# A change to a kernel

A Trainium2 kernel in Tile. Each change is traced through the code before it is run; then its result is given, and at the end why.

## The inputs

From the reference program:

~~~python
D_MODEL = 1024
BATCH = 1
SEQ = 512
DEPTH = 1
D_CONV = 512
CONV_K = 3
N_HEADS = 8
HEAD_DIM = 64
D_ATTN = N_HEADS * HEAD_DIM
N_IDX_HEADS = 8
IDX_DIM = 64
TOPK_MAX = 256
Q_BLOCK = 128
N_BUCKETS = 32
MAX_EXACT = 16
MAX_DISTANCE = 128
D_FF = -(-8 * D_MODEL // (3 * 256)) * 256
EPS = 1e-6
PROJ_SIZES = (
    D_CONV, D_CONV, D_CONV,
    D_ATTN, HEAD_DIM, HEAD_DIM,
    N_IDX_HEADS * IDX_DIM, IDX_DIM,
    N_IDX_HEADS,
    D_MODEL, D_MODEL,
)
N_PROJ = int(sum(PROJ_SIZES))
PROJ_SPLITS = [int(v) for v in np.cumsum(PROJ_SIZES)[:-1]]
QK_NOPE_DIM = 64
QK_ROPE_DIM = 32
V_HEAD_DIM = 64
Q_LORA_RANK = 384
KV_LORA_RANK = 256
ROPE_BASE = 10000.0
QK_DIM = QK_NOPE_DIM + QK_ROPE_DIM
ATTN_WIDTH = N_HEADS * V_HEAD_DIM
CONV_CHANNELS = 512
CONV_KERNEL = 31
N_GROUPS = 4
EXPERTS_PER_GROUP = 8
TOP_K_IN_GROUP = 2
D_EXPERT = 128
SPLIT_POINTS = tuple(int(v) for v in np.cumsum([Q_LORA_RANK, KV_LORA_RANK, QK_ROPE_DIM, 2 * CONV_CHANNELS]))
def setup_inputs(seed=0):
    out = dict(first_inputs(seed))
    for name, value in second_inputs(seed + 1).items():
        if name != "x":
            out[name + "_2"] = value
    return out
def setup_inputs(seed=0):
    import zlib
    import numpy as np
    out = dict(_drawn_inputs(seed))
    spreads = {}
    factors = {'b_gate': 8.0,
     'g_ffn': 3.578,
     'ada_b_2': 3.328,
     'norm1_g_2': 8.0,
     'norm2_g_2': 5.184,
     'q_norm_g_2': 8.0,
     'kv_norm_g_2': 8.0,
     'conv_b_2': 8.0,
     'conv_ln_g_2': 8.0,
     'conv_ln_b_2': 8.0,
     'router_group_b_2': 8.0,
     'router_expert_b_2': 7.902,
     'final_norm_g_2': 2.764}
    for name, (base, spread) in spreads.items():
        noise = np.random.default_rng([zlib.crc32(name.encode()), seed]).standard_normal(out[name].shape)
        drawn = base * np.exp(spread * noise) if base else spread * noise
        out[name] = __import__('jax').numpy.asarray(drawn.astype(out[name].dtype))
    for name, factor in factors.items():
        out[name] = (out[name] * factor).astype(out[name].dtype)
    return out
~~~

## The kernel

This version passes the check below. Parts that the changes do not touch are left out, as marked.

~~~python
import math
from contextlib import ExitStack
from itertools import chain
import numpy as np
import concourse.bass as bass
import concourse.tile as tile
from concourse import mybir
F32 = mybir.dt.float32
F32R = mybir.dt.float32r
I32 = mybir.dt.int32
ACT = mybir.ActivationFunctionType
ALU = mybir.AluOpType
AX = mybir.AxisListType
PSUM = bass.MemoryType.PSUM
P = 128
S = 512
D = 1024
NB = 4
DB = 8
EPS = 1e-6
NEG = -1e30
FB = 22
NG = 16 + 8
NL = 4
TAP = (0, 4, 6, 8, 8, 8, 8, 8)
LNK = 1
LNQ = 1
XD = 3
GK = 5
GQ = 4
UQ = {}
TAG = 6
GV = 3
LNG = ()
GCN = 11
GLA = (3, 0, 0, 0, 0, 0, 0, 0)
CO = (0, 0, 1, 1, 1, 1, 1, 1)
HIN = 1
PV1 = ()
PV2 = (0, 2)
NB_ = 33
NT_ = 7
NC_ = 35
HO2 = 1
HO1 = 0
NP2 = (0, 2)
HON = "ho"
STA = 1
GB1 = (1, 1, 1, 1, 1, 1, 1, 1, 0, 0)
NGA = 4
SC = (4, 4, 99, 4)
TOP = 3
GA1 = (0, 0, 0, 1, 0, 1, 0, 1, 1, 0)
NW = 9
NX = 9
NR = 12
NM = 7
NQ = 3
AHEAD = 2
FUR = 10
XQ = 2
FLY = 3
ADA = (0,0,0,0,0,0,4,4), 16
EXA = (0, 0, 3, 3)
EXP = (3, 0, 0, 3, 3, 3, 3, 0)
BF16 = mybir.dt.bfloat16
def tile_blocks(W, cols, K, mc):
    W = W[:, cols]
    M = W.shape[1] // P
    return np.ascontiguousarray(
        W.reshape(K, P, M // mc, mc, P).transpose(2, 1, 3, 0, 4))
def fcol(v):
    return np.ascontiguousarray(v.reshape(-1, P).T)
def rel_bucket_np(n):
    n = np.maximum(n, 0)
    large = 16 + (np.log(np.maximum(n, 1).astype(np.float32) / np.float32(16))
                  / np.float32(math.log(8)) * np.float32(16)).astype(np.int32)
    return np.where(n < 16, n, np.minimum(large, 31))
V1 = {}
_o = 0
for _n, _w in [("g_mix", 8), ("b_gate", 16), ("conv_w", 12), ("g_ffn", 8), ("g_final", 8)]:
    V1[_n] = _o
    _o += _w
NV1 = _o
V2 = {}
_o = 0
for _n, _w in [("norm1_g", 8), ("norm2_g", 8), ("q_norm_g", 3), ("kv_norm_g", 2), ("conv_w", 124),
               ("conv_b", 4), ("ln_g", 4), ("ln_b", 4), ("c", 8), ("ada_b", 48), ("g_fin", 8)]:
    V2[_n] = _o
    _o += _w
NV2 = _o
def arrays(i):
    a = {}
    cat = np.concatenate
    a["xT"] = np.ascontiguousarray(i["x"][0].T.reshape(DB, P, S).transpose(1, 0, 2))
    W = i["w_in"][0]
    r = np.arange
    idx = cat([r(2688, 2752), r(2688, 2752), r(2176, 2688), r(2048, 2112),
               r(2048, 2112), r(1536, 2048)])
    a["w_qk"] = tile_blocks(W, idx, DB, 1)
# ... lines 101 to 122 left out
    W = i["w_in_2"][0]
# ... lines 124 to 154 left out
    a["pos"] = np.ascontiguousarray(pos)
    a["posc"] = np.ascontiguousarray(pos.reshape(NB, P).T)
    cw = i["conv_w_2"][0]
    a["vec2"] = cat([fcol(i["norm1_g_2"][0]), fcol(i["norm2_g_2"][0]), fcol(i["q_norm_g_2"][0]),
                     fcol(i["kv_norm_g_2"][0]),
                     np.ascontiguousarray(cw.T.reshape(4, P, 31).transpose(1, 0, 2)).reshape(P, 124),
                     fcol(i["conv_b_2"][0]), fcol(i["conv_ln_g_2"][0]), fcol(i["conv_ln_b_2"][0]),
                     fcol(i["c_2"][0]), fcol(i["ada_b_2"][0]), fcol(i["final_norm_g_2"])], 1)
    cst = np.zeros((P, 896), np.float32)
    cst[:, :128] = np.eye(P)
    cst[:, 128:256] = 1.0 / D
    cst[:, 256:384] = r(P)[:, None] < r(P)[None, :]
    cst[:, 768:896] = np.where(r(P)[None, :] <= r(P)[:, None], 0.0, NEG)
    a["cst"] = cst
    mc = np.zeros((P, 264), np.float32)
    mc[:, 0:8] = 8.0 - r(8)
    mc[:, 8:40] = 128.0 * (r(32) // 16 * 8 + r(32) % 8) + 64.0 * (r(32) // 8 % 2)
    mc[:, 40:72] = 2048.0 - 64.0 - mc[:, 8:40]
    mc[:, 72:88] = r(16)
    mc[:, 88:112] = r(NG)
    mc[:, 112:240] = r(P)
    mc[:, 240:264] = np.stack([r(P)[:, None] + 0 * r(8), r(P)[:, None] * 0 + r(8) % NB, np.ones((P, 8))],
                              2).reshape(P, 24)
    a["moec"] = mc
    inv = (np.float32(10000.0) ** (-r(0, 32, 2, dtype=np.float32) / np.float32(32))).astype(np.float32)
    rc = np.zeros((P, 4), np.float32)
    rc[64:, 0] = np.tile(inv, 4)
    rc[64:96, 1] = 0.25
    rc[64:96, 2] = np.float32(math.pi / 2)
    rc[64:, 3] = 1.0
    rc[96:112, 3] = -1.0
    a["rc"] = rc
    oh = np.zeros((32, 640), np.float32)
    d = 511 - r(640)
    oh[rel_bucket_np(d), r(640)] = 1.0
    a["oh"] = oh
    return a
def build(tc, A, out, taps=None):
    nc = tc.nc
    ctx = ExitStack()
    E = ctx.enter_context
    kpool = E(tc.tile_pool(name="kp", bufs=1))
    dram = E(tc.tile_pool(name="dr", bufs=1, space=bass.MemoryType.DRAM))
    wpool = E(tc.tile_pool(name="w", bufs=1))
    psp = E(tc.tile_pool(name="ps", bufs=1, space=PSUM))
    lpool_cm = tc.tile_pool(name="l", bufs=1, side="right")
    lpool = lpool_cm.__enter__()
    epool_cm = tc.tile_pool(name="e", bufs=1)
    epool = epool_cm.__enter__()
    V, G = nc.vector, nc.gpsimd
    TT, STT, TS = V.tensor_tensor, V.scalar_tensor_tensor, V.tensor_scalar
    act = nc.scalar.activation
    mm = nc.tensor.matmul
    keep = tc.keep_in_program_order
    BUFS = {"b": NB_, "t": NT_, "c": NC_}
    LATE = {"h", "x", "ah", "v", "cc", "m2"}
    EARLY = {"xg", "q", "sc", "mk", "cv", "e", "p", "mA", "hid", "rt", "yc", "lat", "qn", "kn", "kp", "k", "u", "qa", "ka", "q2", "cm", "vv", "im", "ho"}
    late = []
    def blk(name, dt=F32):
        if late:
            return late[0].tile([P, S], dt, tag="t", bufs=3, name=name)
        pool, tag = (lpool, "b") if name in LATE else (epool, "c") if name in EARLY else (lpool, "t")
        return pool.tile([P, S], dt, tag=tag, bufs=BUFS[tag], name=name)
    def psum(tag, name=None):
        return psp.tile([P, S], F32, tag=tag, bufs={"mm": 3, "lg": 2, "tp": 2, "po": 1}[tag],
                        name="p" + (name or tag))
    def raw_tile(name="raw", dt=F32):
        return wpool.tile([P, D], dt, tag="w", bufs=NW, name=name)
    def f(t):
        return t.bitcast(F32)
    def const(name, shape, dt=F32, src=None):
        t = kpool.tile(list(shape), dt, name=name)
        nc.sync.dma_start(t, A[name] if src is None else src)
        return t
    vec = const("vec1", (P, NV1))
    cst = kpool.tile([P, 384], F32, name="cst")
    ident, ones = cst[:, 0:128], cst[:, 128:256]
    one1 = kpool.tile([P, P], F32, name="one1")
    G.memset(one1, 1.0)
    def vcol(n, j, w=1):
        o = V1[n] + j
        return vec[:, o:o + w]
    def vcol2(n, j, w=1):
        o = V2[n] + j
        return vec2[:, o:o + w]
    def split(v, hi, lo, scale=None, eng=None):
        if scale is None:
            act(hi, v, ACT.Copy)
            (eng or V).tensor_tensor(lo, v, f(hi), ALU.subtract)
        else:
            act(hi, v, ACT.Copy, scale=scale)
            STT(lo, v, scale, f(hi), ALU.mult, ALU.subtract)
    def pair_of(name):
        return blk(name, F32R), blk(name, F32R)
    def spill(t):
        d = dram.tile([P, S], F32, name="spill%d" % len(spills))
        spills.append(d)
        nc.sync.dma_start(d, t)
        return d
    spills = []
    def fetch(d, name):
        t = blk(name)
        nc.sync.dma_start(t, d)
        return t
    def wload(src, n):
        raw = raw_tile()
        nc.sync.dma_start(raw[:, :n], src)
        return raw
    def wsplit(raw, n, eng=None):
        wh, wl = raw_tile("wh", F32R), raw_tile("wl", F32R)
        act(wh[:, :n], raw[:, :n], ACT.Copy)
        (eng or G).tensor_tensor(wl[:, :n], raw[:, :n], f(wh[:, :n]), ALU.subtract)
        return wh, wl
    def mm3(ps, wh, wl, o, K, xs, M=P, first=True, last=True):
        n = 3 * K
        j = 0
        for w, i in ((wh, 0), (wh, 1), (wl, 0)):
            for k in range(K):
                mm(ps, w[:, o + k * M:o + (k + 1) * M], xs[k][i],
                   start=(first and j == 0), stop=(last and j == n - 1))
                j += 1
    def dense(name, K, xs, evac, src=None, m0=0, lead=0, eng=None, raws=None,
              loaded=None):
        src = A[name] if src is None else src
        C, _, mc = src.shape[:3]
        c0 = lead // mc
        if lead:
            ws, pss = [], []
            for c in range(c0):
                raw = raws[c] if raws else wload(src[c].rearrange("p m k c -> p (m k c)"), mc * K * P)
                if loaded:
                    loaded(c, raw)
                w = wsplit(raw, mc * K * P, eng)
                for j in range(mc):
                    ws.append((*w, j * K * P))
                    pss.append(psum("mm", name))
            yield
            for k in range(K):
                for (wh, wl, o), ps in zip(ws, pss):
                    o += k * P
                    mm(ps, wh[:, o:o + P], xs[k][0], start=(k == 0), stop=False)
                    mm(ps, wh[:, o:o + P], xs[k][1], start=False, stop=False)
                    mm(ps, wl[:, o:o + P], xs[k][0], start=False, stop=(k == K - 1))
            yield
            for m, ps in enumerate(pss):
                evac(m0 + m, ps)
                yield
        for c in range(c0, C):
            w = src[c].rearrange("p m k c -> p (m k c)")
            if K <= DB:
                raw = wload(w, mc * K * P)
                if loaded:
                    loaded(c, raw)
                wh, wl = wsplit(raw, mc * K * P)
                for j in range(mc):
                    ps = psum("mm", name)
                    mm3(ps, wh, wl, j * K * P, K, xs)
                    evac(m0 + c * mc + j, ps)
                    yield
            else:
                ps = psum("mm", name)
                for k0, k1 in ((0, 6), (6, K)):
                    n = (k1 - k0) * P
                    wh, wl = wsplit(wload(w[:, k0 * P:k1 * P], n), n)
                    mm3(ps, wh, wl, 0, k1 - k0, xs[k0:k1], first=(k0 == 0), last=(k1 == K))
                evac(m0 + c, ps)
                yield
    def go(g, between=None):
        for i, _ in enumerate(g):
            if between:
                between(i)
    def rsqrt4(v, new, out=None):
        u, y = new(), new()
        TS(y.bitcast(I32), v.bitcast(I32), -0.5, float(0x5F3759DF), ALU.mult, ALU.add)
        for n in range(3):
            TT(u, v, y, ALU.mult)
            STT(u, u, -0.5, y, ALU.mult, ALU.mult)
            STT(y if n < 2 or out is None else out, u, 1.5, y, ALU.add, ALU.mult)
        return y if out is None else out
    def four(name="r4"):
        return kpool.tile([P, NB], F32, tag="r4", bufs=12, name=name)
    def spread(r4, out=None):
        dg = blk("s")
        ps = psum("tp", "spread")
        for b in range(NB):
            o = slice(b * P, (b + 1) * P)
            TS(dg[:, o], ident, r4[:, b:b + 1], None, ALU.mult)
            mm(ps[:, o], one1, dg[:, o])
        out = blk("s") if out is None else out
        act(out, ps, ACT.Copy)
        return out
    def rstd_of(ms, scale=1.0, out=None):
        a = four()
        TS(a, ms[:, :NB], scale, EPS, ALU.mult, ALU.add)
        return spread(rsqrt4(a, four), out)
    class Ssq:
        def __init__(self, eng=None):
            self.acc, self.eng = None, eng or V
        def add(self, t, scale=1.0):
            if self.acc is None:
                self.acc = blk("acc")
                act(self.acc, t, ACT.Square, scale=scale)
            else:
                sq = blk("sq")
                act(sq, t, ACT.Square, scale=scale)
                self.eng.tensor_tensor(self.acc, self.acc, sq, ALU.add)
        def done(self, *more):
            ps = psum("tp", "ssq")
            ts = self.acc, *more
            for b in range(NB):
                for i, t in enumerate(ts):
                    mm(ps[:, b:b + 1], t[:, b * P:(b + 1) * P], ones[:, 0:1], start=(i == 0),
                       stop=(i == len(ts) - 1), skip_group_check=True)
            return ps
    x = [blk("x") for _ in range(DB)]
    first = []
    for k in range(DB):
        nc.sync.dma_start(x[k], A["xT"][:, k])
        if k in (0, 2, 4):
            first.append(wload(A["w_qk"][k // 2].rearrange("p m k c -> p (m k c)"), D))
    nc.sync.dma_start(cst[:, :256], A["cst"][:, :256])
    nc.sync.dma_start(cst[:, 256:], A["cst"][:, 256:384])
    cmask = blk("cm")
    nc.sync.dma_start(cmask, A["cst"][:, 384:])
    xg = []
    for k in range(DB):
        a = pair_of("xg")
        split(x[k], *a, scale=vcol("g_mix", k))
        xg.append(a)
    ik, kk, iqs, qs = [], [], [], []
    NDEF = 5
    g = dense("w_qk", DB, xg, lambda m, ps: ev_qk(m, ps), src=A["w_qk"][0:NDEF], lead=3, eng=V, raws=first)
    next(g)
    ssq = Ssq(G)
    for k in range(DB):
        ssq.add(x[k])
    r = rstd_of(ssq.done())
    next(g)
    h = []
    def norm_h():
        for k in range(DB):
            t = blk("t")
            STT(t, x[k], vcol("g_mix", k), r, ALU.mult, ALU.mult)
            a = pair_of("h")
            split(t, *a, eng=G if k % 2 else V)
            h.append(a)
    def ev_qk(m, ps):
        if m < NDEF:
            t = blk("t")
            TT(t, ps, r, ALU.mult)
            ps = t
        if m in (0, 5):
            s = 1.0 if m == 0 else -0.125
            a = pair_of("q")
            (ik if m == 0 else kk).append(a)
            split(ps, *a, scale=s)
            return
        for j in range(2):
# ... lines 413 to 422 left out
    ps = psum("mm", "vi")
# ... lines 424 to 426 left out
    ps = psum("tp")
# ... lines 428 to 430 left out
    iw = kpool.tile([P, NB, 8], F32, name="iw")
# ... lines 432 to 435 left out
    def score(b, i):
        W = (b + 1) * P
        if i == 0:
            sc[b] = blk("sc")
        acc = sc[b][:, :W]
        ps = psum("lg", "score")
        lq = iqs[i][:, b * P:(b + 1) * P]
        mm(ps[:, :W], lq, ik[0][0][:, :W], start=True, stop=False)
        mm(ps[:, :W], lq, ik[0][1][:, :W], start=False, stop=True)
        rl = blk("rl")
        act(rl[:, :W], ps[:, :W], ACT.Relu)
        STT(acc, rl[:, :W], iw[:, b, i:i + 1], cmask[:, S - W:] if i == 0 else acc, ALU.mult, ALU.add)
    def topk(b, j):
        W = (b + 1) * P
        acc = sc[b][:, :W]
        m8 = kpool.tile([P, 8], F32, name="m8", tag="m8", bufs=2)
        keep(V.max(m8, acc))
        keep(V.match_replace(acc, m8, acc, -3e38))
        if j == 15:
            mk[b] = blk("mk")[:, :W]
            TS(mk[b], acc, -2e38, -NEG, ALU.is_gt, ALU.mult)
    class Tasks:
        def __init__(self, *ts):
            self.ts = list(ts)
        def run(self, n):
            for fn, *a in self.ts[:n]:
                fn(*a)
            del self.ts[:n]
# ... lines 464 to 469 left out
    TS(mk[0], cmask[:, 384:], -1.0, None, ALU.mult)
    oh, bs = raw_tile("oh")[:32, :640], raw_tile("bs")[:8, :640]
    nc.sync.dma_start(oh, A["oh"])
    rel = const("rel", (32, 8))
    bd = dram.tile([8, 640], F32, name="bd")
    for o, n in ((0, 512), (512, 128)):
        ps = psum("tp")
        mm(ps[:8, :n], rel, oh[:, o:o + n])
        TS(bs[:, o:o + n], ps[:8, :n], -1.0, None, ALU.mult)
    nc.sync.dma_start(bd, bs)
    bt = dram.tile([8, P, S], F32, name="bt")
    nc.sync.dma_start(bt, bass.AP(tensor=bd.tensor, offset=bd.offset + 127,
                                    ap=[[640, 8], [-1, P], [1, S]]))
    vec2 = const("vec2", (P, NV2))
# ... lines 484 to 488 left out
    adac = kpool.tile([P, 48], F32, name="adac")
    cpad = kpool.tile([P, DB, 32], F32, name="cpad")
    G.memset(cpad, 0.0)
    act(cpad[:, :, 0], vec2[:, V2["c"]:V2["c"] + 8], ACT.Silu)
    trib = kpool.tile([P, P], BF16, name="trib")
    oneb = kpool.tile([P, P], BF16, name="oneb")
    G.tensor_copy(trib, cst[:, 256:384])
    tri2 = kpool.tile([32, 64], BF16, name="tri2")
    G.tensor_copy(tri2[:, :32], cst[:32, 256:288])
    G.tensor_tensor(tri2[:, 32:], cst[:32, 256:288], cst[:32, :32], ALU.add)
    moeb = kpool.tile([P, 176], BF16, name="moeb")
# ... lines 500 to 523 left out
    def beside(i):
        scores.run(SC[3])
        if not scores.ts:
            tops.run(TOP)
    go(dense("w_cv", DB, h, ev_cv), beside)
    gts = {}
    def ev_ga(m, ps):
        t = blk("g")
        act(t, ps, ACT.Sigmoid, bias=vcol("b_gate", m))
        gts[m] = t
    mA = []
    def ev_ya(m, ps):
        t = blk("mA")
        TT(t, ps, gts[m], ALU.mult)
        mA.append(t)
    ga, ya = dense("w_ga", DB, h, ev_ga), dense("w_ya", 4, chl, ev_ya)
    for _ in range(NGA):
# ... lines 541 to 546 left out
    def ev_gs(m0, bias, now=0):
        def ev(m, ps):
            t = blk("g")
            act(t, ps, ACT.Sigmoid if m < now else ACT.Identity, bias=bias(m0 + m))
            gd[m0 + m] = spill(t), m < now
        return ev
    def gate(m):
        d, done = gd[m]
        g = fetch(d, "g")
        if not done:
            act(g, g, ACT.Sigmoid)
        return g
    gb = dense("w_gb", DB, h, ev_gs(8, lambda m: vcol("b_gate", m)))
    def ada(c):
        ps = psum("lg", "ada")
# ... lines 562 to 574 left out
    mx, sm, ri = (kpool.tile([P, 8, NB], F32, name=n) for n in ("mx", "sm", "ri"))
    ex, pos_ = {}, {}
    def softmax(h_, b):
        e, r = ex[h_][b], ri[:, h_, b:b + 1]
        act(e, e, ACT.Exp, scale=-1.0, bias=mx[:, h_, b:b + 1], accum_out=sm[:, h_, b:b + 1])
        V.reciprocal(r, sm[:, h_, b:b + 1])
        (G if b in NP else V).tensor_scalar(e, e, r, None, ALU.mult)
    NP = ()
    def head_out(j, po, hi, lo, c=0):
        a, b = slice(64 * j, 64 * j + 64), slice(64 - 64 * j, 128 - 64 * j)
        t = blk(HON)
        act(t[a, c:], po[b, c:], ACT.Copy)
        TT(t[a, c:], po[a, c:], t[a, c:], ALU.add)
        if c:
            act(t[a, :c], po[a, :c], ACT.Copy)
        act(hi[a], t[a], ACT.Copy)
        HO.tensor_tensor(lo[a], t[a], f(hi[a]), ALU.subtract)
    HO = G if HO1 else V
    def copy(v, a, b):
        if v:
            V.tensor_copy(a, b)
        else:
            act(a, b, ACT.Copy)
    strips = {}
    def logits1(h_, b):
        if b == 0:
            for i in range(h_ if h_ else 0, min(h_ + STA, 8)):
                if i not in strips:
                    strips[i] = blk("st")
                    nc.sync.dma_start(strips[i], bt[i])
            e0, e1, e2 = blk("e"), blk("e"), blk("e")
            ex[h_] = [e0[:, 384:], e1[:, :256], e0[:, :384], e2]
        W = (b + 1) * P
        ps = psum("lg")
# ... lines 609 to 612 left out
        G.tensor_tensor(e, strips[h_][:, S - W:], mk[b], ALU.add)
        V.tensor_tensor_reduce(e, ps[:, :W], e, 1.0, 3e38, ALU.add, ALU.min, mx[:, h_, b:b + 1])
    ahl = []
    def values1(h_, s):
        if s == 0:
            if h_ % 2 == 0:
                ahl.append(pair_of("ah"))
            pos_[h_] = psum("po")
        e, po = ex[h_], pos_[h_]
# ... lines 622 to 624 left out
        pts[s] = blk("p")
        o = s * P
        copy(s in PV1, pts[s][:, o:], pt[:, o:])
        if s < 2:
            return
        j = h_ % 2
        a, b = po[64 * j:64 * j + 64], po[64 - 64 * j:128 - 64 * j]
        for d, c in V1S[s]:
            mm((a, b)[d][:, c * P:], vi_[:, c], pts[c][:, c * P:], start=(c < 2), stop=(c > 1),
               skip_group_check=True)
        if s == NB - 1:
            head_out(j, po, *ahl[h_ // 2], P)
            ex.pop(h_)
    pts = {}
    V1S = {2: ((0, 0), (1, 1)), 3: ((1, 2), (0, 3))}
    for h_ in range(8 + 2):
        for b in range(NB):
            if h_ >= 2:
                values1(h_ - 2, b)
            if 1 <= h_ < 9:
                softmax(h_ - 1, b)
            if h_ < 8:
                logits1(h_, b)
        for _ in range(GB1[h_]):
            next(gb, None)
        if h_ >= 2:
            adas.run(ADA[0][h_ - 2])
        for _ in range(GA1[h_]):
            next(ga, None)
            next(ya, None)
    go(gb)
    for _ in range(DB):
        next(ga, None)
        next(ya, None)
    mg = []
    def ev_yb(m, ps):
        t = gate(8 + m)
        TT(t, ps, t, ALU.mult)
        G.tensor_tensor(t, t, mA[m], ALU.add)
        a = pair_of("h")
        split(t, *a)
        mg.append(a)
    go(dense("w_yb", 4, ahl, ev_yb, lead=2))
    x = [fetch(A["xT"][:, k], "x") for k in range(DB)]
    ssq = Ssq()
    h = []
    def ev_o(m, ps):
        TT(x[m], ps, x[m], ALU.add)
        ssq.add(x[m])
        a = pair_of("xg")
        split(x[m], *a, scale=vcol("g_ffn", m))
        h.append(a)
    go(dense("w_o1", DB, mg, ev_o, lead=3))
    C1 = 6.28125
    C2 = 4059 * 2.0 ** -21
    C3 = 2 * math.pi - C1 - C2
    MAG = 1.5 * 2.0 ** 23
    def rope_tables():
        rt = blk("rt")
        ang, kk, q = blk("t"), blk("t"), slice(64, P)
        posb = blk("posb", I32)
        nc.sync.dma_start(posb, A["pos"].broadcast_to([P, S]))
        V.tensor_copy(rt[q], posb[q])
        TS(ang[q], rt[q], rc[q, 0:1], None, ALU.mult)
        TS(kk[q], ang[q], 1 / (2 * math.pi), rc[q, 1:2], ALU.mult, ALU.add)
        TS(kk[q], kk[q], MAG, MAG, ALU.add, ALU.subtract)
        for cc in (C1, C2, C3):
            STT(ang[q], kk[q], -cc, ang[q], ALU.mult, ALU.add)
        TS(ang[q], ang[q], rc[q, 2:3], 3.1415925, ALU.add, ALU.min)
        TS(ang[q], ang[q], -3.1415925, None, ALU.max)
        act(rt[q], ang[q], ACT.Sin)
        TS(rt[q], rt[q], rc[q, 3:4], None, ALU.mult)
        return rt
    def masks():
        posb = blk("posb", I32)
        nc.sync.dma_start(posb, A["pos"].broadcast_to([P, S]))
        def parts(src, n):
            o = []
            for s, op in ((12, ALU.arith_shift_right), (4095, ALU.bitwise_and)):
                t = blk("t", I32)[:, :n]
                TS(t, src, s, None, op)
                u = blk("t")[:, :n]
                V.tensor_copy(u, t)
                o.append(u)
            return o
        kh_, kl_ = parts(posb, S)
        qh_, ql_ = parts(posc, NB)
# ... lines 712 to 721 left out
    gs1 = kpool.tile([P, 8], F32, name="gs1")
# ... lines 723 to 725 left out
    for half in range(2):
        hid = []
        st = {}
        def ev_gu(m, ps):
            t = blk("t")
            if m % 2 == 0:
                TT(t, ps, r, ALU.mult)
                act(t, t, ACT.Silu)
                G.tensor_tensor(t, t, r, ALU.mult)
                st["g"] = t
            else:
                TT(t, ps, st["g"], ALU.mult)
                a = pair_of("h" if len(hid) < 9 else "hid")
                split(t, *a)
                hid.append(a)
        if half == 0:
            r = rstd_of(ssq.done(), out=blk("m2"))
        go(dense("w_gu", DB, h, ev_gu, src=A["w_gu"][half * 22:(half + 1) * 22]),
           lambda i: i % 6 == 4 and 24 - len(adas.ts) < ADA[1] and adas.run(1))
        def ev_d(m, ps):
            TT(x[m], ps, x[m], ALU.add)
            if half:
                a = pair_of("xg")
                split(x[m], *a, scale=gs1[:, m:m + 1])
                xg.append(a)
                s1.add(x[m])
                s2.add(x[m], scale=vcol("g_final", m))
# ... lines 753 to 758 left out
    KQ = 96
# ... lines 760 to 765 left out
    def rope(ps, d):
        b = blk("t")
        TT(d[lo_], ps[lo_], rt[lo_], ALU.mult)
        TT(b[lo_], ps[hi_], rt[hi_], ALU.mult)
        G.tensor_tensor(d[lo_], d[lo_], b[lo_], ALU.add)
# ... lines 771 to 784 left out
    def lat_norm(first, n, g, o, neg):
        r = rstd_of(ssl[first].done(), D / (n * P))
        g = vcol2(g, 0, n)
        if neg:
            TS(g, g, -sc_, None, ALU.mult)
        for j in range(n):
            t = lat[first + j]
            STT(t, t, g[:, j:j + 1], r, ALU.mult, ALU.mult)
            o.append(pair_of("qn" if neg else "kn"))
            split(t, *o[j])
    pc = psum("lg", "shift")
    shc = kpool.tile([P, NL], F32, name="shc")
    shr = blk("rt")
    def shift(c, raw):
        o = slice(c * P, (c + 1) * P)
        for k in range(DB):
            mm(pc[:1, o], adac[:, k:k + 1], raw[:, k * P:(k + 1) * P], start=(k == 0), stop=(k == DB - 1))
        act(shr[:1, o], pc[:1, o], ACT.Copy)
        if c >= NL - 2:
            ps = psum("lg", "shift")
            for j in range(0 if c < NL - 1 else c, c + 1):
                mm(ps[:, j:j + 1], shr[:1, j * P:(j + 1) * P], one1[:1, :1])
                act(shc[:, j:j + 1], ps[:, j:j + 1], ACT.Copy)
    g = dense("w_lat", DB, xg, ev_lat, src=A["w_lat"][0:NL], lead=3, loaded=shift)
    next(g)
    ps1, ps2 = s1.done(), s2.done()
    t = four()
    TS(t, ps1[:, :NB], EPS, EPS * EPS, ALU.mult, ALU.add)
    TT(t, ps2[:, :NB], t, ALU.add)
    r12 = spread(rsqrt4(t, four))
    h = []
    for k in range(DB):
        t = blk("t")
        STT(t, x[k], gs1[:, k:k + 1], r12, ALU.mult, ALU.mult)
        a, b = pair_of("h")
        act(a, t, ACT.Identity, bias=adac[:, k:k + 1])
        STT(b, t, adac[:, k:k + 1], f(a), ALU.add, ALU.subtract)
        h.append((a, b))
    go(g)
    go(dense("w_lat", DB, h, ev_lat, src=A["w_lat"][NL:], m0=NL))
    yc = []
    cs = {}
    taps31 = Tasks()
    def tap31(y, u, j, k):
        s = 30 - k
        w = vcol2("conv_w", 31 * j + k)
        if s == 0:
            keep(TS(y, u, w, vcol2("conv_b", j), ALU.mult, ALU.add))
        else:
            keep(STT(y[:, s:], u[:, :S - s], w, y[:, s:], ALU.mult, ALU.add))
    def ev_cv2(m, ps):
        j, w = divmod(m, 2)
        if w == 0:
            cs["s"] = blk("t")
            act(cs["s"], ps, ACT.Sigmoid)
            return
        u, y = blk("u"), blk("yc")
        TT(u, ps, cs["s"], ALU.mult)
        yc.append(y)
        taps31.ts += [(tap31, y, u, j, k) for k in range(30, -1, -1)]
    xd = []
    def beside(i):
        taps31.run(TAP[i])
        if i == LNK:
            lat_norm(3, 2, "kv_norm_g", kn, False)
        if i == LNQ:
            lat_norm(0, 3, "q_norm_g", qn, True)
        if i == XD:
            r1 = rstd_of(ps1)
            for k in range(DB):
                STT(x[k], x[k], vcol("g_final", k), r1, ALU.mult, ALU.mult)
                xd.append(spill(x[k]))
    go(dense("w_cv2", DB, h, ev_cv2), beside)
    def values_in():
        wh, wl = wsplit(wload(A["w_uv"].rearrange("p k c -> p (k c)"), 1024), 1024)
        for b in range(NB):
            ps = psum("mm", "v")
            n = 0
            for i, w in ((0, wh), (1, wh), (0, wl)):
                for k in range(2):
                    mm(ps, kn[k][i][:, b * P:(b + 1) * P], w[:, k * S:(k + 1) * S],
                       start=(n == 0), stop=(n == 5))
                    n += 1
            vh.append(blk("v"))
            act(vh[b], ps, ACT.Copy)
    vh = []
    qa, ka, ks, qq = [], [], {}, {}
    def ev_q(m, ps):
        t = blk("qa")
        act(t[:64], ps[:64], ACT.Copy)
        rope(ps, t)
        qa.append(t)
    def keys():
        wk = wsplit(wload(A["w_uk"][0].rearrange("p m k c -> p (m k c)"), 1024), 1024)
        for i in range(4):
            ps = psum("mm", "k")
            mm3(ps, *wk, i * 2 * P, 2, kn)
            for j in range(2):
                t = blk("ka")
                act(t[:64], ps[64 * j:64 * j + 64], ACT.Copy)
                G.tensor_copy(t[lo_], kp[0][lo_])
                ka.append(t)
    def head_in(h_):
        for n, t, d in (("k", ka[h_], ks), ("q2", qa[h_], qq)):
            d[h_] = pair_of(n)
            act(d[h_][0][:KQ], t[:KQ], ACT.Copy)
            G.tensor_tensor(d[h_][1][:KQ], t[:KQ], f(d[h_][0][:KQ]), ALU.subtract)
    def logits2(h_, b):
        q, k = qq[h_], ks[h_]
        ps = psum("lg")
        for n, (qi, ki) in enumerate(((0, 0), (0, 1), (1, 0))):
            mm(ps, q[qi][:KQ, b * P:(b + 1) * P], k[ki][:KQ], start=(n == 0), stop=(n == 2))
        e = blk("e")
        V.tensor_tensor_reduce(e, ps, mk[b], 1.0, 3e38, ALU.add, ALU.min, mx[:, h_, b:b + 1])
        ex.setdefault(h_, []).append(e)
    def values2(h_, s):
        if s == 0:
            if h_ % 2 == 0:
                ahl.append(pair_of("ah"))
            pos_[h_] = psum("po")
        e, po = ex[h_], pos_[h_]
# ... lines 906 to 913 left out
        if s == NB - 1:
            head_out(h_ % 2, po, *ahl[h_ // 2])
            ex.pop(h_)
    cc = []
    def conv_norm():
        sy = blk("t")
# ... lines 920 to 922 left out
        ps = psum("tp", "ln")
# ... lines 924 to 929 left out
        for j in range(4):
            (G if j in LNG else V).tensor_tensor(yc[j], yc[j], r, ALU.mult)
            act(yc[j], yc[j], ACT.Silu, scale=vcol2("ln_g", j), bias=vcol2("ln_b", j))
            a = pair_of("cc")
            split(yc[j], *a, eng=G if j in LNG else V)
            cc.append(a)
    uq = dense("w_uq", 3, qn, ev_q)
    gates = chain(dense("w_gb2", DB, h, ev_gs(8, lambda m: 0.0, DB)), dense("w_ga2", DB, h, ev_gs(0, lambda m: 0.0, DB - sum(GLA))))
# ... lines 938 to 944 left out
        for _ in range(UQ.get(i, i >= GQ)):
# ... lines 946 to 952 left out
    def ev_co(m, ps):
        t = blk("m2")
        TT(t, ps, gate(8 + m), ALU.mult)
        mA.append(t)
    co = dense("w_co", 4, cc, ev_co)
    ahl = []
    NP, HO = NP2, (G if HO2 else V)
# ... lines 960 to 965 left out
                softmax(h_ - 1, b)
            if h_ < 8:
                logits2(h_, b)
            if h_ < 7 and b == HIN:
                head_in(h_ + 1)
        if h_ >= 2:
            for _ in range(GLA[h_ - 2]):
                next(gates)
            for _ in range(CO[h_ - 2]):
                next(co)
    go(gates)
    go(co)
    def ev_oa(m, ps):
        g = gate(m)
        TT(g, ps, g, ALU.mult)
        G.tensor_tensor(g, g, mA[m], ALU.add)
        a = mgp.tile([P, S], F32R, tag="mg", bufs=16, name="mg"), mgp.tile([P, S], F32R, tag="mg", bufs=16, name="mg")
        split(g, *a)
        mg.append(a)
    epool_cm.__exit__(None, None, None)
    mx = E(tc.tile_pool(name="mx", bufs=1, reuse_waits="tile"))
    mgp_cm = tc.tile_pool(name="mg", bufs=1, reuse_waits="tile")
    mgp = mgp_cm.__enter__()
    adas.run(99)
    gs2 = kpool.tile([P, 8], F32, name="gs2")
    STT(gs2, adac[:, 32:40], 1.0, vcol2("norm2_g", 0, 8), ALU.add, ALU.mult)
    def row(c, out):
        for q in range(2):
            dg = blk("s")
            pt = psum("lg", "row")
            for k in range(4):
                o = slice(k * P, (k + 1) * P)
                TS(dg[:, o], ident, c[:, 4 * q + k:4 * q + k + 1], None, ALU.mult)
                mm(pt[:, o], one1, dg[:, o])
            act(out[:, q * S:(q + 1) * S], pt, ACT.Copy)
    pb = psum("lg", "rb")
    for k in range(DB):
        t = blk("t")[:, :P]
        TS(t, one1, adac[:, 24 + k:25 + k], None, ALU.mult)
        mm(pb[:, :36], t, wr[:, k], start=(k == 0), stop=(k == DB - 1))
    rb = kpool.tile([P, 36], F32, name="rb")
    TT(rb, pb[:, :36], br, ALU.add)
    TT(wr, wr, gs2.unsqueeze(2).to_broadcast([P, DB, 36]), ALU.mult)
    def x_tile(name):
        return mx.tile([P, D], F32, tag="x", bufs=2, name=name)
    x = {}
    def fetch_x(m):
        if m < DB:
            t = x_tile("x")
            for j in range(2):
                x[m + j] = t[:, j * S:(j + 1) * S]
                nc.sync.dma_start(x[m + j], xd[m + j])
    ml, mr = [], []
    loads = []
    order = [e + j for b in (0, 16) for e in range(b, b + 8) for j in (0, 8)]
    THIRDS = [(n, j) for n in range(30) for j in range(3)] + [(30, 0), (30, 1), (31, 0), (31, 1), (30, 2), (31, 2)]
    we = {}
    nt = [0]
    def third():
        i = nt[0] % (NX + NR + NW + NM)
        nt[0] += 1
        if i < NX:
            return mx.tile([P, D], F32, tag="we", bufs=NX, name="we")
        if i < NX + NR:
            return mr[0].tile([P, D], F32, tag="we", bufs=NR, name="we")
        if i < NX + NR + NW:
            return raw_tile("we")
        return ml[0].tile([P, D], F32, tag="we", bufs=NM, name="we")
    def load(src, j, after=False):
        w = third()
        d = keep(nc.sync.dma_start(w, src[:, j * D:(j + 1) * D]))
        if after:
            tc.add_manual_dep(d.ins, loads[-FLY].ins.name, mybir.DependencyInfo(
                mybir.DependencyClass.Sync, mybir.DependencyReason.DATA), reason="loads in flight")
        loads.append(d)
        return w
    def more(n, after=False):
        for _ in range(n):
            e, j = THIRDS[len(we)]
            we[e, j] = load(A["we"][order[e]], j, after)
    def loaded(c, raw):
        if c == 1:
            fetch_x(0)
            fetch_x(2)
        more(EXA[c])
    go(dense("w_oa", 4, ahl, ev_oa, lead=2, loaded=loaded))
    lpool_cm.__exit__(None, None, None)
    mr.append(E(tc.tile_pool(name="mr", bufs=1, side="right", reuse_waits="tile")))
    late.append(mr[0])
    xp_cm = tc.tile_pool(name="xp", bufs=1, reuse_waits="tile")
    xp = xp_cm.__enter__()
    htok = dram.tile([S, D], F32, name="htok")
    acc = dram.tile([S, D], F32, name="acc")
    ssq = Ssq()
    x3t = [xp.tile([P, D], F32, tag="x3t", bufs=NB, name="x3t") for _ in range(NB)]
    gt2r = mr[0].tile([P, D], F32, name="gt2r")
    row(adac[:, 40:48], gt2r)
    pr = psum("po", "router")
    lgf, pss = [], []
    def ev_o2(m, ps):
        if m in (2, 4):
            fetch_x(m + 2)
        if m == DB - 1:
            lgf.append(x_tile("lgf"))
            act(lgf[0][:36, :S], pr[0:36], ACT.Copy)
        STT(x[m], ps, adac[:, 16 + m:17 + m], x[m], ALU.mult, ALU.add)
        if m < DB - 1:
            ssq.add(x[m])
        else:
            sq = blk("sq")
            act(sq, x[m], ACT.Square)
            pss.append(ssq.done(sq))
        o = 64 * (m % 2)
        mm(pr[o:o + 36], wr[:, m], x[m], start=(m < 2), stop=(m >= 6))
        pt = psum("lg", "x3t")
        for b in range(NB):
            nc.tensor.transpose(pt[:, b * P:(b + 1) * P], x[m][:, b * P:(b + 1) * P], ident)
        for b in range(NB):
            o = slice(b * P, (b + 1) * P)
            act(x3t[b][:, m * P:(m + 1) * P], pt[:, o], ACT.Copy)
        if m % XQ == XQ - 1:
            o = slice((m + 1 - XQ) * P, (m + 1) * P)
            for d in (htok, acc):
                for b in range(NB):
                    nc.sync.dma_start(d[b * P:(b + 1) * P, o], x3t[b][:, o])
    o2 = dense("w_o2", DB, mg, ev_o2, lead=3, loaded=lambda c, raw: more(EXP[c]))
    next(o2)
    go(o2)
    xp_cm.__exit__(None, None, None)
    mgp_cm.__exit__(None, None, None)
    ml.append(E(tc.tile_pool(name="ml", bufs=1, reuse_waits="tile")))
    slots = dram.tile([NG * P, 4], F32, name="slots")
    a = four()
    TS(a, pss[0][:, :NB], 1.0, EPS, ALU.mult, ALU.add)
    r4 = rsqrt4(a, four)
    lgs = lgf[0][:36, S:]
    TT(lgs, pr[64:100], lgf[0][:36, :S], ALU.add)
    pl = psum("tp", "logits")
    for b in range(NB):
        nc.tensor.transpose(pl[:, b * 36:(b + 1) * 36], lgs[:, b * P:(b + 1) * P], ident[:36, :36])
    more(NX + NR + NW - len(we))
    small = {"new": lambda: ml[0].tile([P, D], F32, tag="q", bufs=NQ, name="q")}
    late_, last_ = {"new": lambda: x_tile("col")}, {"new": lambda: x_tile("cmp")}
    def sm_(*shape, dt=F32, of=small):
        n = int(np.prod(shape)) // (2 if dt == BF16 else 1)
        if "t" not in of or of["o"] + n > D:
            of["t"], of["o"] = of["new"](), 0
        o = of["o"]
        of["o"] = o + n
        t = of["t"][:, o:o + n]
        if dt != F32:
            t = t.bitcast(dt)
        return t if len(shape) == 1 else t.rearrange(
            "p (a b) -> p a b" if len(shape) == 2 else "p (a b c) -> p a b c" if len(shape) == 3
            else "p (a b c d) -> p a b c d", **dict(zip("abcd"[1:len(shape)], shape[1:])))
# ... lines 1121 to 1123 left out
    def bc(t, n):
        return t.unsqueeze(len(t.shape)).to_broadcast(list(t.shape) + [n])
    def first_max(v, n, prio):
        m, oh_, c = sm_(NB), sm_(NB, n), sm_(NB)
        V.tensor_reduce(m, v, AX.X, ALU.max)
        TT(oh_, v, bc(m, n), ALU.is_equal)
        TT(oh_, oh_, prio.unsqueeze(1).to_broadcast([P, NB, n]), ALU.mult)
        V.tensor_reduce(c, oh_, AX.X, ALU.max)
        TT(oh_, oh_, bc(c, n), ALU.is_equal)
        return m, oh_
    gm, og = first_max(rl[:, :, 0:4], 4, moec[:, 4:8])
    ge, gv, d = (kpool.tile([P, *n], F32, name=c) for c, n in (("ge", [NB, 4]), ("gv", [NB]), ("dw", [NB])))
# ... lines 1136 to 1160 left out
    nx = kpool.tile([32, P], BF16, name="nx")
# ... lines 1162 to 1168 left out
    def eb(t):
        return t.unsqueeze(1).to_broadcast([P, NB, 32])
# ... lines 1171 to 1195 left out
    slt = kpool.tile([P, NG, 4], F32, name="slt")
    sidx = kpool.tile([P, NG, 2], I32, name="sidx")
# ... lines 1198 to 1232 left out
    ei = kpool.tile([P, 17], I32, name="ei")
    def further_tiles():
        ci = sm_(33, of=last_)
        V.tensor_copy(ci[:, :32], cx[:, 32:64])
        t = sm_(16, 32, dt=BF16, of=last_)
        TT(t, ci[:, :32].unsqueeze(1).to_broadcast([P, 16, 32]), bc(moec[:, 72:88], 32), ALU.is_le)
        ef = sm_(16, of=last_)
        V.tensor_reduce(ef, t, AX.X, ALU.add)
        TS(ef, ef, 31.0, None, ALU.min)
        V.tensor_copy(ei[:, 0:16], ef)
        TS(ci[:, 32:33], ci[:, 31:32], 1.0, None, ALU.max)
        V.tensor_copy(ei[:, 16:17], ci[:, 32:33])
    def gather(si_, n=P):
        xg = ml[0].tile([P, D], F32, tag="q", bufs=NQ, name="xg")
        nc.gpsimd.indirect_dma_start(
            out=xg[:n], out_offset=None, in_=htok,
            in_offset=bass.IndirectOffsetOnAxis(ap=si_[:n, 0:1], axis=0))
        return xg
    def hidden(ws, xg, st):
        n = 64 * len(ws)
        for q in range(2):
            o = slice(q * S, (q + 1) * S)
            act(xg[:n, o], xg[:n, o], ACT.Copy, scale=st[:n, 3:4])
        xt = x_tile("xt").rearrange("p (k t) -> p k t", k=DB)
        for q in range(2):
            pt = psum("tp")
            for j in range(4):
                k, o = 4 * q + j, slice(j * P, j * P + n)
                nc.tensor.transpose(pt[:, o], xg[:n, k * P:(k + 1) * P], ident[:n, :n])
                if j % 2:
                    act(xt[:, k, :n], pt[:, o], ACT.Identity, scale=gs2[:, k:k + 1], bias=adac[:, 24 + k:25 + k])
                else:
                    TS(xt[:, k, :n], pt[:, o], gs2[:, k:k + 1], adac[:, 24 + k:25 + k], ALU.mult, ALU.add)
        pg = psum("lg")
        for k in range(DB):
            for j, w in enumerate(ws):
                mm(pg[64 * j:64 * j + 64, :256], xt[:, k, 64 * j:64 * j + 64],
                   w[k // 4][:, k % 4 * 256:(k % 4 + 1) * 256], start=(k == 0), stop=(k == DB - 1))
        hs = mr[0].tile([P, 2, P], F32, tag="hs", bufs=2, name="hs")
        act(hs[:n, 0], pg[:n, 0:128], ACT.Silu)
        STT(hs[:n, 1], pg[:n, 128:256], st[:n, 2:3], hs[:n, 0], ALU.mult, ALU.mult)
        return hs
    def down(ws, hs, y):
        n = 64 * len(ws)
        pt = psum("tp")
        nc.tensor.transpose(pt[:, :n], hs[:n, 1], ident[:n, :n])
        ht = mr[0].tile([P, P], F32, tag="ht", bufs=2, name="ht")
        V.tensor_copy(ht[:, :n], pt[:, :n])
        for q in range(2):
            py = psum("mm")
            for j, w in enumerate(ws):
                mm(py[64 * j:64 * j + 64], ht[:, 64 * j:64 * j + 64], w[2][:, q * S:(q + 1) * S])
            TT(y[:n, q * S:(q + 1) * S], py[:n], gt2r[:n, q * S:(q + 1) * S], ALU.mult)
    def add(ws, hs, dst):
        n = 64 * len(ws)
        y = ml[0].tile([P, D], F32, tag="y", bufs=2, name="y")
        down(ws, hs, y)
        nc.gpsimd.indirect_dma_start(
            out=acc, out_offset=bass.IndirectOffsetOnAxis(ap=dst[:n], axis=0),
            in_=y[:n], in_offset=None, bounds_check=S - 1, oob_is_err=False, compute_op=ALU.add)
    def further(t):
        ev = nc.sync.value_load(ei[0:1, bass.ds(t, 1)], min_val=0, max_val=31)
        src = A["we"][bass.ds(ev, 1)].rearrange("o p n -> p (o n)")
        return [[load(src, j) for j in range(3)]]
    seq = list(range(FUR)) + [16] + list(range(FUR, 16))
    xgs, hss, wes = {}, {}, {}
    def weights(i):
        g = seq[i]
        if g == 16:
            wes[i] = further(0)
            return
        more(6 * g + 6 - len(we), True)
        wes[i] = [[we[n, j] for j in range(3)] for n in (2 * g, 2 * g + 1)]
    def fetch_rows(g):
        return gather(sidx[:, g], 64 if g == 16 else P)
    for i in range(AHEAD):
        xgs[i] = fetch_rows(seq[i])
    rest_of_slots()
    further_tiles()
    more(NM, True)
    for i in range(17):
        if i + AHEAD < 17:
            xgs[i + AHEAD] = fetch_rows(seq[i + AHEAD])
        if i == 12:
            keep(nc.sync.dma_start(slots[16 * P:].rearrange("(g p) c -> p g c", p=P), slt[:, 16:]))
        weights(i)
        hss[i] = hidden(wes[i], xgs.pop(i), slt[:, seq[i]])
        if i:
            add(wes.pop(i - 1), hss.pop(i - 1), sidx[:, seq[i - 1], 1:2])
    oh = x_tile("oh").bitcast(F32R)[:, :S].rearrange("p (b t) -> p b t", b=NB)
    for b in range(NB):
        TS(oh[:, b], it128, float(P * b), slt[:, seq[16], 1:2], ALU.add, ALU.is_equal)
    gfr = ml[0].tile([P, D], F32, tag="q", bufs=NQ, name="gfr")
    row(vcol2("g_fin", 0, 8), gfr)
    ntl = nc.values_load(ei[0:1, 16:17], min_val=1, max_val=16)
    with tc.For_i(1, ntl) as t:
        st = mr[0].tile([P, 4], F32, name="lsl")
        nc.sync.dma_start(st[:64], slots[bass.ds(16 * P + 64 * t, 64)])
        ix = mr[0].tile([P, 2], I32, name="lix")
        V.tensor_copy(ix[:64], st[:64, 0:2])
        w = further(t)
        add(w, hidden(w, gather(ix, 64), st), ix[:, 1:2])
    fin = []
    for b in range(NB):
        fin.append(raw_tile("fin"))
        (nc.scalar if b % 2 else nc.sync).dma_start(fin[b], acc[b * P:(b + 1) * P])
    y, yh, yl = x_tile("y"), raw_tile("yh", F32R), raw_tile("yl", F32R)
    down(wes[16], hss[16], y)
    for q in range(2):
        o = slice(q * S, (q + 1) * S)
        split(y[:, o], yh[:, o], yl[:, o])
    for b in range(0, NB, 2):
        ms = mr[0].tile([P, 2], F32, tag="ms", bufs=2, name="ms")
        for j in range(2):
            t = fin[b + j]
            for q in range(2):
                o = slice(q * S, (q + 1) * S)
                ps = psum("mm")
                mm(ps, oh[:, b + j], yh[:, o], start=True, stop=False)
                mm(ps, oh[:, b + j], yl[:, o], start=False, stop=True)
                TT(t[:, o], ps, t[:, o], ALU.add)
            act(ml[0].tile([P, D], F32, tag="y", bufs=2, name="sq"), t, ACT.Square, accum_out=ms[:, j:j + 1])
        TS(ms, ms, 1.0 / D, EPS, ALU.mult, ALU.add)
        r = rsqrt4(ms, lambda: mr[0].tile([P, 2], F32, tag="rs1", bufs=4, name="rs1"))
        for j in range(2):
            t = fin[b + j]
            STT(t, t, r[:, j:j + 1], gfr, ALU.mult, ALU.mult)
            (nc.scalar if j else nc.sync).dma_start(out[(b + j) * P:(b + j + 1) * P], t)
    ctx.close()
def kernel(**inputs):
    import concourse.bacc as bacc
    from concourse.bass_utils import run_bass_kernel_spmd
    nc = bacc.Bacc("TRN2", target_bir_lowering=False, num_devices=1)
    arrs = arrays({n: np.asarray(v) for n, v in inputs.items()})
    args = {n: nc.dram_tensor("in_" + n, a.shape, mybir.dt.from_np(a.dtype), kind="ExternalInput").ap()
            for n, a in arrs.items()}
    out = nc.dram_tensor("out_0", (S, D), F32, kind="ExternalOutput").ap()
    with tile.TileContext(nc, schedule_with_timeline_sim=True) as tc:
        build(tc, args, out)
    r = run_bass_kernel_spmd(nc, [{"in_" + n: a for n, a in arrs.items()}], core_ids=[0])
    return r.results[0]["out_0"].reshape(1, S, D)
~~~

## The check

Each version is built for the chip and then run in the instruction-level simulator with its race detector on. The run must end, and the outputs must be finite and agree with the reference within bounds. A version can fail by a data race, a semaphore race, a deadlock, NaN or inf, wrong values, a read of memory that it has not written, or a refusal by the build. The simulator fills memory that was never written with NaN and refuses most reads of bytes that still belong to an earlier tile. Tile gives a tile its slot at its first write; tiles of one tag take their slots in the order in which the code first writes them, while other ready work may be reordered; a deadlock over slots is found when the kernel is built.

## Change 1, to the kernel above

~~~diff
--- before.py
+++ after.py
@@ -38,9 +38,9 @@
 HIN = 1
 PV1 = ()
 PV2 = (0, 2)
-NB_ = 33
+NB_ = 28
 NT_ = 7
-NC_ = 35
+NC_ = 32
 HO2 = 1
 HO1 = 0
 NP2 = (0, 2)
@@ -54,7 +54,7 @@
 NW = 9
 NX = 9
 NR = 12
-NM = 7
+NM = 9
 NQ = 3
 AHEAD = 2
 FUR = 10
@@ -195,6 +195,7 @@
     E = ctx.enter_context
     kpool = E(tc.tile_pool(name="kp", bufs=1))
     dram = E(tc.tile_pool(name="dr", bufs=1, space=bass.MemoryType.DRAM))
+    xpool = E(tc.tile_pool(name="x", bufs=1, reuse_waits="tile"))
     wpool = E(tc.tile_pool(name="w", bufs=1))
     psp = E(tc.tile_pool(name="ps", bufs=1, space=PSUM))
     lpool_cm = tc.tile_pool(name="l", bufs=1, side="right")
@@ -207,7 +208,7 @@
     mm = nc.tensor.matmul
     keep = tc.keep_in_program_order
     BUFS = {"b": NB_, "t": NT_, "c": NC_}
-    LATE = {"h", "x", "ah", "v", "cc", "m2"}
+    LATE = {"h", "ah", "v", "cc", "m2"}
     EARLY = {"xg", "q", "sc", "mk", "cv", "e", "p", "mA", "hid", "rt", "yc", "lat", "qn", "kn", "kp", "k", "u", "qa", "ka", "q2", "cm", "vv", "im", "ho"}
     late = []
     def blk(name, dt=F32):
@@ -366,7 +367,12 @@
                     mm(ps[:, b:b + 1], t[:, b * P:(b + 1) * P], ones[:, 0:1], start=(i == 0),
                        stop=(i == len(ts) - 1), skip_group_check=True)
             return ps
-    x = [blk("x") for _ in range(DB)]
+    def x_tile(name):
+        return xpool.tile([P, D], F32, tag="x", bufs=4, name=name)
+    x = []
+    for k in range(DB // 2):
+        t = x_tile("x")
+        x += [t[:, :S], t[:, S:]]
     first = []
     for k in range(DB):
         nc.sync.dma_start(x[k], A["xT"][:, k])
@@ -842,7 +848,6 @@
         TT(u, ps, cs["s"], ALU.mult)
         yc.append(y)
         taps31.ts += [(tap31, y, u, j, k) for k in range(30, -1, -1)]
-    xd = []
     def beside(i):
         taps31.run(TAP[i])
         if i == LNK:
@@ -853,7 +858,6 @@
             r1 = rstd_of(ps1)
             for k in range(DB):
                 STT(x[k], x[k], vcol("g_final", k), r1, ALU.mult, ALU.mult)
-                xd.append(spill(x[k]))
     go(dense("w_cv2", DB, h, ev_cv2), beside)
     def values_in():
         wh, wl = wsplit(wload(A["w_uv"].rearrange("p k c -> p (k c)"), 1024), 1024)
@@ -1006,15 +1010,6 @@
     rb = kpool.tile([P, 36], F32, name="rb")
     TT(rb, pb[:, :36], br, ALU.add)
     TT(wr, wr, gs2.unsqueeze(2).to_broadcast([P, DB, 36]), ALU.mult)
-    def x_tile(name):
-        return mx.tile([P, D], F32, tag="x", bufs=2, name=name)
-    x = {}
-    def fetch_x(m):
-        if m < DB:
-            t = x_tile("x")
-            for j in range(2):
-                x[m + j] = t[:, j * S:(j + 1) * S]
-                nc.sync.dma_start(x[m + j], xd[m + j])
     ml, mr = [], []
     loads = []
     order = [e + j for b in (0, 16) for e in range(b, b + 8) for j in (0, 8)]
@@ -1044,9 +1039,6 @@
             e, j = THIRDS[len(we)]
             we[e, j] = load(A["we"][order[e]], j, after)
     def loaded(c, raw):
-        if c == 1:
-            fetch_x(0)
-            fetch_x(2)
         more(EXA[c])
     go(dense("w_oa", 4, ahl, ev_oa, lead=2, loaded=loaded))
     lpool_cm.__exit__(None, None, None)
@@ -1063,8 +1055,6 @@
     pr = psum("po", "router")
     lgf, pss = [], []
     def ev_o2(m, ps):
-        if m in (2, 4):
-            fetch_x(m + 2)
         if m == DB - 1:
             lgf.append(x_tile("lgf"))
             act(lgf[0][:36, :S], pr[0:36], ACT.Copy)
@@ -1285,7 +1275,7 @@
             TT(y[:n, q * S:(q + 1) * S], py[:n], gt2r[:n, q * S:(q + 1) * S], ALU.mult)
     def add(ws, hs, dst):
         n = 64 * len(ws)
-        y = ml[0].tile([P, D], F32, tag="y", bufs=2, name="y")
+        y = x_tile("y")
         down(ws, hs, y)
         nc.gpsimd.indirect_dma_start(
             out=acc, out_offset=bass.IndirectOffsetOnAxis(ap=dst[:n], axis=0),
@@ -1351,7 +1341,7 @@
                 mm(ps, oh[:, b + j], yh[:, o], start=True, stop=False)
                 mm(ps, oh[:, b + j], yl[:, o], start=False, stop=True)
                 TT(t[:, o], ps, t[:, o], ALU.add)
-            act(ml[0].tile([P, D], F32, tag="y", bufs=2, name="sq"), t, ACT.Square, accum_out=ms[:, j:j + 1])
+            act(x_tile("sq"), t, ACT.Square, accum_out=ms[:, j:j + 1])
         TS(ms, ms, 1.0 / D, EPS, ALU.mult, ALU.add)
         r = rsqrt4(ms, lambda: mr[0].tile([P, 2], F32, tag="rs1", bufs=4, name="rs1"))
         for j in range(2):
~~~

### Trace

1. The diff, hunk by hunk.
- Constants: `NB_` 33 to 28 (tag "b", `lpool`), `NC_` 35 to 32 (tag "c", `epool`).
- `NM` 7 to 9 (tag "we" in `ml[0]`).
- New pool `xpool`, entered on `ctx`, open to the end of the kernel.
- "x" leaves `LATE`, so `blk("x")` now resolves to another tag.
- `x_tile` moves to the top: `xpool`, tag "x", `bufs=4`, shape [128, 1024]. The first `x` is eight halves of four such tiles.
- `xd` and `spill(x[k])` are removed.
- The old `x_tile`, `x = {}` and `fetch_x` are removed, with their calls in `loaded` and `ev_o2`.
- `y` in `add` and `sq` in the tail move from tag "y" of `ml[0]` to `x_tile`.

2. The first `x`. For k = 0..3 the tiles take the four slots; `x[0]`, `x[1]` are columns 0:512 and 512:1024 of tile 0, and `x[6]`, `x[7]` the halves of tile 3. Is any half read unwritten? `nc.sync.dma_start(x[k], A["xT"][:, k])` writes all eight before `split(x[k], ...)`, `ssq.add(x[k])` and `norm_h`. The operands are float32 SBUF slices at byte offsets 0 and 2048, legal on ScalarE and VectorE. The printed readers end at `norm_h`, after which the four slots can be released.

3. The second `x`. The diff does not touch this line:
`x = [fetch(A["xT"][:, k], "x") for k in range(DB)]`.
`fetch` calls `t = blk(name)`. In `blk`, `late` is empty at this point, and the choice is
`(lpool, "b") if name in LATE else (epool, "c") if name in EARLY else (lpool, "t")`.
"x" is no longer in `LATE` and is not in the `EARLY` set. So these eight tiles take tag "t" with `bufs=BUFS["t"]`, and `NT_ = 7`. The second `x` is therefore not in `xpool` at all: eight tiles share seven slots.

4. How long do these eight tiles live? Each `x[m]` is written by its DMA, then
- `ev_o`: `TT(x[m], ps, x[m], ALU.add)`, `ssq.add(x[m])`, `split(x[m], ...)`;
- `ev_d`, for both halves: `TT(x[m], ps, x[m], ALU.add)`;
- the `h` loop: `STT(t, x[k], gs1[:, k:k + 1], r12, ...)`;
- `beside` at `i == XD`, and now also `ev_o2`, since `x = {}` is gone.
A slot is released only after all accessors of its tile. No `x[m]` is released before `ev_d` at the earliest.

5. The fetch loop by hand. Tiles of one tag are first written in the order of the code. Earlier "t"-tag tiles (the `gate` fetch "g" in `ev_yb`, read by `split(t, *a)`) end with `w_yb`, so at best all seven slots come free.
- k = 0: `x[0]` takes slot 1 of 7.
- k = 3: `x[3]` takes slot 4.
- k = 6: `x[6]` takes slot 7; none is free.
- k = 7: the DMA into `x[7]` needs a release of one of `x[0]..x[6]`.

Can one be released without `x[7]`? The release of `x[0]` needs `ev_d(0)`, whose `ps` comes from the down projection of `hid`. `hid` comes from `dense("w_gu", DB, h, ev_gu, ...)`, where `mm3` runs k over all eight `xs[k]`, including `h[7]`. `h[7]` is written by `split(x[7], *a, scale=vcol("g_ffn", 7))` in `ev_o(7)`, which reads `x[7]`. The call that drives `ev_d` lies in lines 753 to 758, left out, but `ev_o2` and the `r12` loop give the same dependence in printed lines: `STT(x[m], ps, ...)` in `ev_o2` follows `mg`, far downstream of `x[7]`. The same holds for `x[1]..x[6]`. The cycle is: write of `x[7]`, release of some `x[m]`, a later reader of `x[m]`, `h[7]`, write of `x[7]`.

6. Does reordering open it? Slots are given at first write, but all eight tiles must be live together for the `w_gu` matmuls and after, whatever the order of other work: eight live tiles against seven slots. In addition `Ssq.add` allocates `blk("acc")` and `blk("sq")`, names in neither set, so also tag "t"; `acc` is written after `x[7]` in tag order and lives until `ssq.done()`. The demand at `ev_o(1)` is eight `x`, one `acc`, one `sq`, ten against seven. `ev_gu` adds `blk("t")` tiles on top. No schedule meets this, so the slot deadlock is certain.

7. Could a space refusal come first? Per partition, in the early phase, a [128, 512] float32 tile is 2 KiB. Tag "b" loses 5 slots, 10 KiB. Tag "c" loses 3 slots, 6 KiB. `xpool` adds 4 × 4 KiB = 16 KiB. The net is 0 bytes. In the late phase `mx` loses its tag "x" (2 × 4 = 8 KiB) while `xpool` holds 16 KiB, a growth of 8 KiB while `mg` and `xp` are open; after `ml` opens, tag "y" goes (8 KiB) and `NM` adds 8 KiB, so the growth stays 8 KiB over the passing version. The earlier net of 0 holds only for the early phase. The total cannot be formed, because `kpool` tiles sit in left-out lines; a refusal for space in the late phase stays possible but is not shown.

8. A second fault behind the first. With `x = {}` and `fetch_x` removed, `ev_o2` reads and writes the second `x`, which lives in `lpool`. `lpool_cm.__exit__` runs after `dense("w_oa", ...)` and before `o2`, and `mr` opens on the same right side. `STT(x[m], ps, adac[...], x[m], ...)` then touches tiles of a closed pool. How the builder treats that use while tracing is not shown in the printed lines, and the Trainium skill does not say. It may raise an error during tracing, before scheduling, or it may extend the dependence. In program order this access is far later than the cycle of step 5.

9. The smaller tags. "b" at 28 no longer carries eight `x`, so its long-lived load falls by 8 while slots fall by 5: during the FFN, 18 "h" tiles of `hid` (9 pairs) and one "m2" are 19 of 28. "c" at 32 keeps its names with three fewer slots; its peak depends on `logits1`, `values1`, `ev_lat` and `masks`, partly left out, and is not counted.

10. Tag "x" late. `lgf`, "col", "cmp", `xt`, `y`, `oh` and `sq` share four slots. In the tail `oh` and `y` hold two, `y` is released after its two `split` calls, and each `sq` is written once with no reader of its body. In `add`, `down` writes `y[:n]` in both halves before the scatter reads `y[:n]`. With `NM = 9` the ring of thirds is 9 + 12 + 9 + 9 = 39, and `more(NM, True)` brings `len(we)` to 39 of 96 entries, within `THIRDS`. These places fit.

11. Weighing. First and certain on every schedule: eight live `x` tiles in tag "t" with seven slots, a cycle that closes at the fetch of `x[7]` and is found when the kernel is built. Possible and able to precede it in the build: an error for the use of `x` after `lpool` closes, or no space in the late phase; neither is shown by the printed lines. The forecast is a deadlock over slots.

Verdict before the run: it deadlocks (chance of passing: 2 in 100).

### Result

The version deadlocked.

~~~text
DeadlockException: Deadlock detected!
Tile x_3044 (needed by I-3045, InstDMACopy from kernel.py::258) is waiting for a slot of tag 't' of pool 'l' (bufs=7); all of that tag's slots are held by x_3030, x_3032, x_3034, x_3036, x_3038, x_3040, x_3042.
Tile pw_gu_3467 (needed by I-3468, InstMatmult from kernel.py::274) is waiting for a slot of tag 'mm' of pool 'ps' (bufs=3); all of that tag's slots are held by pw_gu_3395, pw_gu_3430, pw_o1_3324.
Tile wh_3535 (needed by I-3537, InstActivation from kernel.py::266) is waiting for a slot of tag 'w' of pool 'w' (bufs=9); all of that tag's slots are held by raw_3533, wh_3391, wh_3426, wh_3463, wh_3498, wl_3392, wl_3427, wl_3464, wl_3499.
If the tiles on a line above must be live at the same time, raise bufs= for their tag or give some of them another tag.
  line 1360, in kernel: with tile.TileContext(nc, schedule_with_timeline_sim=True) as tc:
~~~

## Trying a fix

Step 5 found this fault: `x_3044` is its `x[7]`, and `x_3030` to `x_3042` are the seven tiles holding tag 't'. The `pw_gu` and `wh` waits follow. The change left the second fetch; the first `x`, unwritten in printed lines, can stay in `xpool`.

~~~diff
--- before.py
+++ after.py
@@ -672,5 +672,4 @@
         mg.append(a)
     go(dense("w_yb", 4, ahl, ev_yb, lead=2))
-    x = [fetch(A["xT"][:, k], "x") for k in range(DB)]
     ssq = Ssq()
     h = []
~~~

Without the fetch, `ev_o` adds into the halves in `xpool`, which outlives `lpool`, so step 8's closed-pool use goes too. At `lgf`, `x[0]` and `x[1]` have had their last use, so a slot frees. Late in attention, `cc` 8, `v` 4, `ah` 8 and `m2` 8 just fill 28 slots. Risks are tag "c" at 32, late space 8 KiB higher, and any left-out line that likely-unexpectedly changes `x`; a pass is likelier than not. Chance of passing: 77 in 100.

The patched version passed the check.

The pass confirms that deleting the fetch cured the fault: the residual stays in `xpool`, and nothing of the change is given up. It also bears out "c" at 32 and the late space, neither of which the try totals. "Unwritten" is loose: `nc.sync.dma_start(x[k], A["xT"][:, k])` fills `x`; that no line changes it between that load and `ev_o` rests partly on left-out lines, and the outputs that agreed with the reference support it. The patched version was not run on a chip.

## Why change 1 failed

The rule comes from the code and the message: tiles that must be live together cannot outnumber the `bufs` of their tag. In the original kernel "x" was in `LATE`, so the same fetch drew from tag "b" with 33 slots. The diff took the name out of `LATE` and left the fetch to fall through `blk` to its default tag.

On a chip. The build stops while the instructions are being ordered, so no program exists and nothing reaches a chip.

The trace in hindsight. Steps 3 to 5 decided it. Step 5's link through `ev_d` rested on left-out lines and was backed by printed readers. Recounted and right: 10 + 6 = 16 KiB, 8 + 1 + 1 = 10, 18 + 1 = 19, ring 39 of 96.

Steps 7 and 9 formed no full totals. The patched version keeps 28, 32 and 9, so those sizes suffice there, and the late growth of 8 KiB fits. It also keeps `oh`, `y` and `sq` in tag "x", which bears out step 10.

In the failing build neither a space refusal nor an error for `x` after `lpool` closes came first. Step 8's fault is absent from the patched version, where `ev_o2` accesses tiles of `xpool`; its effect alone was not run.

To carry over. When a name is removed from a set that routes tiles to pool tags, find every remaining allocation under that name, helpers such as `fetch` included, and count the tiles live together against `bufs` of the tag they now fall into.
